# A change to a kernel

A Trainium2 kernel in raw Bass. Each change is traced through the code before it is run; then its result is given, and at the end why.

## The inputs

From the reference program:

~~~python
D_MODEL = 1024
BATCH = 1
SEQ = 512
DEPTH = 1
DEC_BATCH = 8
DEC_SEQ = 8
PAST_LEN = 2048
PAGE_SIZE = 128
D_INNER = 2 * D_MODEL
SSD_HEAD_DIM = 64
SSD_HEADS = D_INNER // SSD_HEAD_DIM
SSD_GROUPS = 8
SSD_STATE = 128
SSD_CONV = 4
SSD_CHUNK = 128
CONV_DIM = D_INNER + 2 * SSD_GROUPS * SSD_STATE
ATT_HEADS = 16
ATT_HEAD_DIM = 64
KV_HEADS = 4
GQA_REP = ATT_HEADS // KV_HEADS
ATT_WIDTH = ATT_HEADS * ATT_HEAD_DIM
KV_WIDTH = KV_HEADS * ATT_HEAD_DIM
MOBA_BLOCK = 256
MOBA_TOPK = 3
Q_BLOCK = 128
ROT_DIM = ATT_HEAD_DIM // 4
ROPE_THETA = 500000.0
MEM_TOKENS = 256
MEM_HEADS = 4
MEM_HEAD_DIM = 256
MEM_WIDTH = MEM_HEADS * MEM_HEAD_DIM
D_FF = 2816
FFN_CONV = 3
N_BRANCH = 3
RMS_EPS = 1e-6
NEG_INF = -1e30
IN_SPLITS = (D_INNER, CONV_DIM, SSD_HEADS, ATT_WIDTH, KV_WIDTH, KV_WIDTH, MEM_WIDTH, N_BRANCH * D_MODEL)
D_IN_PROJ = D_INNER + CONV_DIM + SSD_HEADS + ATT_WIDTH + 2 * KV_WIDTH + MEM_WIDTH + N_BRANCH * D_MODEL
~~~

The reference program's inputs, by name, type and shape:

~~~text
x_prompt: float32 [1, 512, 1024]
x_sample: float32 [8, 8, 1024]
cache_k: float32 [1, 160, 128, 4, 64]
cache_v: float32 [1, 160, 128, 4, 64]
cache_mem_k: float32 [1, 8, 256, 4, 256]
cache_mem_v: float32 [1, 8, 256, 4, 256]
state_ssm: float32 [1, 8, 32, 64, 128]
state_conv: float32 [1, 8, 3, 4096]
state_ffn_conv: float32 [1, 8, 2, 5632]
page_table: int32 [8, 16]
mem_prompt: float32 [1, 256, 1024]
norm1_w: float32 [1, 1024]
w_in: float32 [1, 1024, 11808]
ssd_conv_w: float32 [1, 4, 4096]
ssd_conv_b: float32 [1, 4096]
dt_bias: float32 [1, 32]
a_log: float32 [1, 32]
d_skip: float32 [1, 32]
ssd_norm_w: float32 [1, 2048]
mem_norm_w: float32 [1, 1024]
w_mem_kv: float32 [1, 1024, 2048]
w_ssd_out: float32 [1, 2048, 1024]
w_attn_out: float32 [1, 1024, 1024]
w_mem_out: float32 [1, 1024, 1024]
w_o: float32 [1, 1024, 1024]
norm2_w: float32 [1, 1024]
w_up: float32 [1, 1024, 5632]
ffn_conv_w: float32 [1, 3, 5632]
ffn_conv_b: float32 [1, 5632]
w_down: float32 [1, 2816, 1024]
final_norm_w: float32 [1024]
~~~

## The kernel

This version passes the check below. Parts that the changes do not touch are left out, as marked.

~~~python
from collections import namedtuple
from contextlib import ExitStack
import numpy as np
import concourse.bass as bass
from concourse import mybir
F32 = mybir.dt.float32
F32R = mybir.dt.float32r
ALU = mybir.AluOpType
ACT = mybir.ActivationFunctionType
AX = mybir.AxisListType.X
P = 128
D = 1024
KT = D // P
SEQ = 512
NB, DT = 8, 8
TS = NB * DT
T = SEQ + TS
HALF = T // 2
CH = SEQ // P
HEADS = 32
GROUPS = 8
GH = HEADS // GROUPS
SCONV, FCONV = 4, 3
# ... lines 24 to 33 left out
PAST, PAGE = 2048, 128
NPG = PAST // PAGE
MEM = 256
EPS = 1e-6
NEG = -1e30
def offsets(parts):
    at, out = 0, {}
# ... lines 41 to 44 left out
CST, CST_W = offsets([
# ... lines 46 to 48 left out
CST_A = CST["rot"][0]
FEA, FEA_W = offsets([
# ... lines 51 to 67 left out
FFN_PIECES = (8, 8, 6)
class Chain:
    def __init__(self, eng, sem):
        self.e, self.sem, self.base, self.i, self.per, self.local = eng, sem, 0, None, 0, 0
# ... lines 72 to 79 left out
        self.base, self.local, self.i, self.per = self.base + self.local, 0, i, per
# ... lines 81 to 84 left out
def build_program(nc, io):
    ctx = ExitStack()
    with ctx:
        def sb(name, shape, dt=F32):
            return ctx.enter_context(nc.sbuf_tensor(name, shape, dt))
        def stage_sb(stack, name, shape, dt=F32):
            return stack.enter_context(nc.sbuf_tensor(name, shape, dt))
        def sem(name):
            return ctx.enter_context(nc.semaphore(name))
        cst = sb("cst", [P, CST_A])
        fea = sb("fea", [P, FEA_W])
        xn_hi, xn_lo = sb("xn_hi", [P, KT, T], F32R), sb("xn_lo", [P, KT, T], F32R)
        y_hi, y_lo = sb("y_hi", [P, KT, T], F32R), sb("y_lo", [P, KT, T], F32R)
        merged = sb("merged", [P, KT, T])
# ... lines 99 to 106 left out
        def c_(name, p=P):
            at, w = CST[name]
            return cst[0:p, at:at + w] if at < CST_A else cst_b[0:p, at - CST_A:at - CST_A + w]
# ... lines 110 to 112 left out
        ident, ones = c_("ident"), c_("ones")
        dps = ctx.enter_context(nc.psum_tensor("dps", [P, 2, 2, 512], F32))
        psA = ctx.enter_context(nc.psum_tensor("psA", [P, 512], F32))
        psLE = ctx.enter_context(nc.psum_tensor("psLE", [P, 2, 512], F32))
        psL, psE = psLE[:, 0, :], psLE[:, 1, :]
        psY = ctx.enter_context(nc.psum_tensor("psY", [P, 512], F32))
# ... lines 119 to 121 left out
        dense_full = [sem("dense_full0"), sem("dense_full1")]
        dense_free = [sem("dense_free0"), sem("dense_free1")]
# ... lines 124 to 129 left out
        def stage_end(e, own):
            ended[own] += 1
            count = ended[own]
            e.drain().then_inc(stage_done[own], 1)
            for other in range(3):
                e.wait_ge(stage_done[other], count)
        def from_one(count):
            return count + 1
        def two(ap):
            return ap.rearrange("p (h c) -> p h c", h=2)
        def slot(n0, u, i=0, nb=0):
            return (n0 + u) % 2, (n0 + u) // 2 + i * (nb // 2)
        def pe_dense(pe, tile, hi, lo, nk=KT, width=T, ready=None, part=None):
            par, k0 = tile
            first, end = part or (0, nk)
            if first == 0:
                pe.wait_ge(w_split[par], from_one(k0 + 1))
                pe.wait_ge(dense_free[par], k0)
            spans = [(0, 0, width)] if width <= 512 and width != T else [(0, 0, HALF), (1, HALF, HALF)]
            for k in range(first, end):
                if ready:
                    pe.wait_ge(ready[0], ready[1] + k)
                wh, wl = w_hi[:, par, k * P:(k + 1) * P], w_lo[:, par, k * P:(k + 1) * P]
                for j, (w, a) in enumerate(((wh, hi), (wh, lo), (wl, hi))):
                    for b, c0, cw in spans:
                        mm = pe.matmul(dps[:, par, b, 0:cw], w, a[:, k, c0:c0 + cw],
                                       start=(k == 0 and j == 0), stop=(k == nk - 1 and j == 2))
            if end == nk:
                mm.then_inc(dense_full[par], 1)
        nstream = [0]
        def take(count):
            n = nstream[0]
            nstream[0] += count
            return n
# ... lines 164 to 166 left out
        def norm_stage(name, src, wname, hi, lo, width=T, ready={}, plain=None, summed=None, meanwhile=None):
# ... lines 168 to 290 left out
        def cols(ap2, off, w=1):
            return ap2[:, bass.ds(off, w)]
# ... lines 293 to 724 left out
        dt_e, dt_l, dt_t, dt_f = (sem(f"dt_{k}") for k in ("exp", "ln", "tr", "full"))
# ... lines 726 to 844 left out
        def merge_stage(name):
            st = ExitStack()
            gth = stage_sb(st, f"{name}_gth", [P, 2, T])
            tmp = stage_sb(st, f"{name}_tmp", [P, 2, T])
            st.close()
            n0 = take(2 * KT)
            before = merges[0] * KT
            merges[0] += 1
            def pe_f(pe):
                with pe.Fori(0, KT // 2) as i:
                    for u in range(4):
                        gate = u % 2 == 0
                        pe_dense(pe, slot(n0, u, i, 4), xn_hi if gate else y_hi, xn_lo if gate else y_lo)
            def act_f(act):
                with act.Fori(0, KT // 2) as i:
                    for u in (0, 2):
                        par, k0 = slot(n0, u, i, 4)
                        act.wait_ge(merged_done, i * 2 + before)
                        act.wait_ge(dense_full[par], from_one(k0 + 1))
                        act.activation(two(gth[:, u // 2, :]), dps[:, par, :, 0:HALF], ACT.Tanh, scale=0.5).then_inc(dense_free[par], 1)
            def dve_f(dve):
                link = chains["dve"]
                with dve.Fori(0, KT // 2) as i:
                    link.enter(i, 2)
                    for j in range(2):
                        gp, gk = slot(n0, 2 * j, i, 4)
                        par, k0 = slot(n0, 2 * j + 1, i, 4)
                        mv = merged[:].rearrange("p k t -> p (k t)")[:, bass.ds((i * 2 + j) * T, T)]
                        dve.wait_ge(dense_free[gp], gk + 1)
                        dve.wait_ge(dense_full[par], from_one(k0 + 1))
                        ps = dps[:, par, :, 0:HALF]
                        dve.scalar_tensor_tensor(two(tmp[:, j, :]), two(gth[:, j, :]), 1.0, ps, ALU.add, ALU.mult).then_inc(dense_free[par], 1)
                        dve.wait_ge(dense_free[par], k0 + 1)
                        link(dve.tensor_tensor(mv, mv, tmp[:, j, :], ALU.add))
                        dve.sem_inc(merged_done, 1)
                link.leave(KT // 2)
            return Stage(pe_f, act_f, dve_f)
        def merge_first():
# ... lines 883 to 899 left out
            def dve_f(dve):
# ... lines 901 to 904 left out
                dve.wait_ge(dense_free[par], k0 + 1)
                for m in range(KT):
                    par, k0 = MIXER_AT["late", 0, m]
                    mv, t = merged[:, m, :], tmp[:, m % 2, :]
                    dve.wait_ge(dense_full[par], from_one(k0 + 1))
                    dve.tensor_tensor(two(t), two(mv), dps[:, par, :, 0:HALF], ALU.add).then_inc(dense_free[par], 1)
                    dve.wait_ge(dense_free[par], k0 + 1)
                    dve.scalar_tensor_tensor(mv, gates[m], 1.0, t, ALU.add, ALU.mult).then_inc(merged_done, 1)
            return Stage(pe_f, act_f, dve_f)
        merge0 = merge_first()
# ... lines 915 to 924 stand in the diff
        raw, ropet = ps_("raw", [P, T]), ps_("ropet", [P, T])
        ident_r, causal_r = ps_("ident_r", [P, P], F32R), ps_("causal_r", [P, P], F32R)
        k_hi, k_lo = ps_("k_hi", [P, 2, SEQ], F32R), ps_("k_lo", [P, 2, SEQ], F32R)
        keys_only = ExitStack()
        vs = stage_sb(keys_only, "vs", [P, 2, T])
# ... lines 930 to 938 left out
        vt_full, vt_copied = sem("vt_full"), sem("vt_copied")
        kv_out, cst_b_in = sem("kv_out"), sem("cst_b_in")
        n_kv = take(4)
        def rope(dve, link, dst, n_done, n_rot, banks=psLE):
            dve.wait_ge(rot_full, n_rot)
            dve.tensor_tensor(two(ropet[:]), two(c_("sin")), banks[:, :, 0:HALF], ALU.mult)
            link(dve.tensor_tensor(dst, raw[:], c_("cos"), ALU.mult))
            dve.tensor_tensor(dst, dst, ropet[:], ALU.add).then_inc(rope_done, 1)
            dve.wait_ge(rope_done, n_done)
        def pe_rot(pe, src, mat, done, banks=psLE):
            for b in range(2):
                mm = pe.matmul(banks[:, b, 0:HALF], mat, src[:, b * HALF:(b + 1) * HALF], start=True, stop=True)
            mm.then_inc(done, 1)
        def pe_kv(pe):
            def rotated(j):
                par, k0 = slot(n_kv, j)
                pe.wait_ge(dense_free[par], k0 + 1)
# ... lines 956 to 960 left out
            pe_dense(pe, slot(n_kv, 2), xn_hi, xn_lo)
            rotated(1)
            pe_dense(pe, slot(n_kv, 3), xn_hi, xn_lo)
            par, k0 = slot(n_kv, 3)
            pe.wait_ge(dense_free[par], k0 + 1)
            for c in range(CH):
                bank = psA if c < 2 else psY
                for j in range(2):
# ... lines 969 to 976 stand in the diff
                act.wait_ge(rope_done, j + 1)
                act.activation(k_hi[:, j, :], ks[:, j, 0:SEQ], ACT.Copy).then_inc(khi_ready, 1)
            def value(u):
                par, k0 = slot(n_kv, u)
                act.wait_ge(dense_full[par], from_one(k0 + 1))
                act.activation(two(vs[:, u - 2, :]), dps[:, par, :, 0:HALF], ACT.Copy).then_inc(dense_free[par], 1)
            act.dma_start(cst_b[:], io["cst"][:, CST_A:CST_W]).then_inc(cst_b_in, 16)
            for u in range(2):
                par, k0 = slot(n_kv, u)
                act.wait_ge(dense_full[par], from_one(k0 + 1))
                if u:
                    act.wait_ge(rope_done, 1)
                act.activation(two(raw[:]), dps[:, par, :, 0:HALF], ACT.Copy).then_inc(dense_free[par], 1)
# ... lines 990 to 993 left out
            for u in (2, 3):
                par, k0 = slot(n_kv, u)
                act.wait_ge(dense_free[par], k0 + 1)
            act.dma_start(io["kv_t"][:, 2:4, :], vs[:]).then_inc(kv_out, 16)
            act.dma_start(io["kv_t"][:, 0:2, :], ks[:]).then_inc(kv_out, 16)
            act.wait_ge(kv_out, 32)
        def dve_kv(dve):
# ... lines 1001 to 1004 left out
            dve.tensor_copy(causal_r[:], c_("causal")).then_inc(masks_ready, 1)
            for j in range(2):
                rope(dve, link, ks[:, j, :], j + 1, j + 1)
            for j in range(2):
                dve.wait_ge(khi_ready, j + 1)
                dve.tensor_tensor(k_lo[:, j, :], ks[:, j, 0:SEQ], k_hi[:, j, :].bitcast(F32), ALU.subtract).then_inc(klo_ready, 1)
            dve.wait_ge(vt_full, 1)
# ... lines 1012 to 1018 stand in the diff
        yhi_ready, ylo_ready = sem("yhi_ready"), sem("ylo_ready")
        qhi_ready, qlo_ready, qbd_done = sem("qhi_ready"), sem("qlo_ready"), sem("qbd_done")
        def pair_bank(t, i):
            return psLE if i % 2 == 0 else dps[:, slot(n_q, t)[0]]
# ... lines 1023 to 1033 left out
        def pe_rotate(pe, t):
            par, k0 = slot(n_q, t)
            pe.wait_ge(dense_free[par], k0 + 1)
            pe_rot(pe, raw, c_("rot"), rot_full, dps[:, par])
        def pe_scores_q(pe, t, i):
            bank, q, j = pair_bank(t, i), t % 2, t // 4
# ... lines 1040 to 1044 left out
            for n, (a, b) in enumerate(((q_hi2, k_hi), (q_lo2, k_hi), (q_hi2, k_lo))):
                for hh in range(2):
                    rows = slice(hh * 64, hh * 64 + 64)
# ... lines 1048 to 1103 left out
        def act_exp_q(act, t, i):
            act.wait_ge(s_max, t * CH + i + 1)
            for hh in range(2):
                ins = act.activation(probs(i)[:, hh, :], pair_bank(t, i)[:, hh, 0:(i + 1) * P], ACT.Exp, bias=nmax[:, i, hh:hh + 1],
                                     accum_out=psum_[:, i, hh:hh + 1])
            ins.then_inc(s_exp, 1)
        def act_turned(act, t, i):
            for n, heads in enumerate(turn_groups(i)):
                act.wait_ge(t_full, turns_before(t, i) + n + 1)
                dst = prob_t[:, heads[0]:heads[-1] + 1, 0:i + 1, i * P:(i + 1) * P]
                src = psA[:, 0:len(heads) * (i + 1) * P].rearrange("p (h k q) -> p h k q", h=len(heads), q=P)
# ... lines 1115 to 1144 left out
        def dve_sample_q(dve, t):
            j, u = t // 4, t % 4
            for g in range(2):
                rows, col = slice(g * 64, g * 64 + 64), g * 32 + u * DT
# ... lines 1149 to 1159 left out
        def dve_y_q(dve, t):
            dve.wait_ge(yhi_ready, t + 1)
            dve.tensor_tensor(y_lo[:, t, 0:SEQ], psY[:], y_hi[:, t, 0:SEQ].bitcast(F32), ALU.subtract).then_inc(ylo_ready, 1)
        def dve_q(dve):
# ... lines 1164 to 1184 left out
                    dve_sample_q(dve, t + 1)
            dve_norm_q(dve, link, KT - 1, 3)
            dve_y_q(dve, KT - 1)
# ... lines 1188 to 1401 stand in the diff
        vm = ms("vm", [P, 2, D])
        kc = ms("kc", [P, NB, 2, MEM])
        vc = ms("vc", [P, NB, 2, MEM])
# ... lines 1405 to 1408 left out
        normm = norm_stage("normm", memx, "memn", y_hi, y_lo, width=MEM, ready={0: ((mem_in, 16),)})
# ... lines 1410 to 1413 left out
        def pe_mem(pe):
# ... lines 1415 to 1418 left out
            for par in range(2):
                pe.wait_ge(dense_free[par], (n_mem + 2 * KT) // 2 if (n_mem % 2 == 0) else (n_mem + 2 * KT + 1 - par) // 2)
            for kt in range(2):
                for j in range(KT):
# ... lines 1423 to 1425 left out
                    bank = psA if r % 2 == 0 else psY
# ... lines 1427 to 1443 left out
        def dve_mem(dve):
            for r in range(4):
                dve.wait_ge(vmt_full, r + 1)
                bank = psA if r % 2 == 0 else psY
# ... lines 1448 to 1469 left out
        def pe_scores_h(pe, h, i):
            bank = h_bank(i)
            if i == "sample":
# ... lines 1473 to 1476 left out
                for half in range(2):
                    for kt in range(2):
                        for r in range(4):
                            rows, at = quarter(half, r)
# ... lines 1481 to 1667 left out
        def dve_residual(dve, n0, link=None, done=None):
# ... lines 1669 to 1759 left out
        def ffn_part(j0, count, first, ahead):
            skip = 0 if first else 1
# ... lines 1762 to 1765 left out
            done = norm_count[0] * KT
# ... lines 1767 to 1803 left out
        yt = stage_sb(fo_, "yt", [P, KT, T])
# ... lines 1805 to 1808 left out
        def act_out(act):
            act.dma_start(io["ftails"], ftails[:].rearrange("p n k -> p (n k)")).then_inc(out_done, 16)
            for part in range(4):
                act.wait_ge(norm_sems[5], y_from + 2 * part + 2)
                at = slice(2 * part, 2 * part + 2)
                act.dma_start(io["y_t"][:, at, :], yt[:, at, :]).then_inc(out_done, 16)
# ... lines 1815 to 1824 stand in the diff
            pool.sem_inc(w_taken, 1)
            pool.tensor_scalar(w_hi[:, par, :], w_raw[:, par, :], 1.0, 1.0, ALU.mult, ALU.mult).then_inc(w_hi_done, 1)
            pool.wait_ge(w_hi_done, i * 2 + (par + 1))
            for piece in range(4):
# ... lines 1829 to 1863 stand in the diff
            norm1.pe(pe)
            pe_dense(pe, MIXER_AT["dt", 0, 0], xn_hi, xn_lo, ready=(norm_lo, 1))
            stage_end(pe, 0)
# ... lines 1867 to 1869 left out
            stage_end(pe, 0)
            pe_kv(pe)
            stage_end(pe, 0)
# ... lines 1873 to 1880 stand in the diff
            stage_end(pe, 0)
            pe_mem(pe)
            stage_end(pe, 0)
            pe_h(pe)
            stage_end(pe, 0)
            merge2.pe(pe)
            stage_end(pe, 0)
# ... lines 1888 to 1898 left out
        def _(act):
            act.sem_inc(f_hi, 1)
# ... lines 1901 to 1903 left out
            stage_end(act, 1)
            act_dt(act)
            act_mixer(act)
# ... lines 1907 to 1922 stand in the diff
            act_mem(act)
            stage_end(act, 1)
            act_h(act)
            stage_end(act, 1)
            merge2.act(act)
            stage_end(act, 1)
# ... lines 1929 to 1939 left out
        def _(dve):
            dve.sem_inc(f_a, 1)
            dve.sem_inc(f_conv, 1)
            chains["dve"] = Chain(dve, dve_step)
            norm1.dve(dve)
            stage_end(dve, 2)
# ... lines 1946 to 1948 left out
            stage_end(dve, 2)
            dve_kv(dve)
            stage_end(dve, 2)
# ... lines 1952 to 1959 stand in the diff
            dve_mem(dve)
            stage_end(dve, 2)
            dve_h(dve)
            stage_end(dve, 2)
            merge2.dve(dve)
            stage_end(dve, 2)
# ... lines 1966 to 1975 left out
def weight_stream(w_in, w_ssd_out, w_attn_out, w_mem_kv, w_mem_out, w_o, w_up, w_down):
    tiles = []
    def add(w, column, row=0):
        tile = np.zeros((D, P), w.dtype)
        block = w[row:row + D, column:column + P]
        tile[:block.shape[0], :block.shape[1]] = block
        tiles.append(tile.reshape(KT, P, P).transpose(1, 0, 2).reshape(P, D))
# ... lines 1983 to 1987 left out
    gate_at = qm_at + D
# ... lines 1989 to 1994 left out
    across = np.concatenate([heads_across(t) for t in range(KT)])
    def branch(number, w):
        for m in range(KT):
            add(w_in, gate_at + number * D + m * P)
            add(w, m * P)
    for kind, g, m in MIXER:
        if kind == "dt":
            add(w_in, dt_at)
        elif kind == "in":
            add(w_in, in_columns(g)[m])
        elif kind == "gate":
            add(w_in, gate_at + m * P)
        else:
            add(w_ssd_out, m * P, 0 if kind == "out" else D)
    for column in (k_at, k_at + P, v_at, v_at + P):
        add(w_in, column)
# ... lines 2011 to 2017 stand in the diff
        add(w_in, qm_at + m * P)
    branch(2, w_mem_out)
# ... lines 2020 to 2022 left out
    for piece, count in enumerate(FFN_PIECES):
        first, last = piece == 0, piece == len(FFN_PIECES) - 1
        for _ in range(count + first - last):
# ... lines 2026 to 2031 left out
def constants():
    out = np.zeros((P, CST_W), np.float32)
    def put(name, a):
        at, _ = CST[name]
        out[:a.shape[0], at:at + a.shape[1]] = a
    i, s, e, b = np.arange(P), np.arange(TS), np.arange(DT), np.arange(NB)
    same = s[:, None] // DT == s[None] // DT
# ... lines 2039 to 2045 left out
    rot, swap = np.zeros((P, P)), np.zeros((P, P))
# ... lines 2047 to 2053 left out
    at = np.arange(2 * TS - DT)[None] - (TS - DT)
# ... lines 2055 to 2059 left out
    cos, sin = np.ones((P, T)), np.zeros((P, T))
    for row in (0, 8, 64, 72):
# ... lines 2062 to 2069 left out
def per_feature(inp):
    out = np.zeros((P, FEA_W), np.float32)
    def put(name, a):
        at, _ = FEA[name]
# ... lines 2074 to 2077 left out
    def rows(a, tiles):
# ... lines 2079 to 2116 left out
    arrays, io = {}, {}
# ... lines 2118 to 2120 left out
        io[name] = nc.dram_tensor(f"{name}_dram", a.shape, mybir.dt.from_np(a.dtype), kind="ExternalInput").ap()
    for name, shape in outs.items():
        io[name] = nc.dram_tensor(f"{name}_dram", shape, F32, kind="ExternalOutput").ap()
# ... lines 2124 to 2142 left out
~~~

## The check

Each version is built for the chip and then run in the instruction-level simulator with its race detector on. The run must end, and the outputs must be finite and agree with the reference within bounds. A version can fail by a data race, a semaphore race, a deadlock, NaN or inf, wrong values, a read of memory that it has not written, or a refusal by the build. The simulator fills memory that was never written with NaN and refuses most reads of bytes that still belong to an earlier tile.

## Change 1, to the kernel above

~~~diff
--- before.py
+++ after.py
@@ -915,10 +915,9 @@
         att = ExitStack()
         as_ = lambda n, s, d=F32: stage_sb(att, n, s, d)
         ks = as_("ks", [P, 2, T])
-        v_new = as_("v_new", [TS, 256])
+        v_new = as_("v_new", [P, 256])
         cst_b = as_("cst_b", [P, CST_W - CST_A])
         qbd = as_("qbd", [P, 2, NB, 64])
-        ys = as_("ys", [64, 16, TS])
         pro = ExitStack()
         ps_ = lambda n, s, d=F32: stage_sb(pro, n, s, d)
         v_tok = ps_("v_tok", [P, CH, 256])
@@ -969,8 +968,9 @@
                     mm = pe.transpose(bank[:, (c % 2) * 256 + j * P:(c % 2) * 256 + (j + 1) * P], vs[:, j, c * P:(c + 1) * P], ident)
             mm.then_inc(vt_full, 1)
             pe.wait_ge(vt_copied, 1)
-            for j in range(2):
-                mm = pe.transpose(psA[0:TS, j * P:(j + 1) * P], vs[:, j, SEQ:T], ident)
+            for half in range(2):
+                for j in range(2):
+                    mm = pe.matmul(psA[half * TS:half * TS + TS, j * P:(j + 1) * P], vs[:, j, SEQ:T], ident, start=True, stop=True)
             mm.then_inc(vt_full, 1)
         def act_kv(act):
             def key_high(j):
@@ -1012,7 +1012,7 @@
             dve.tensor_copy(v_tok[:, 0:2, :], psA[:].rearrange("p (c f) -> p c f", c=2))
             dve.tensor_copy(v_tok[:, 2:4, :], psY[:].rearrange("p (c f) -> p c f", c=2)).then_inc(vt_copied, 1)
             dve.wait_ge(vt_full, 2)
-            dve.tensor_copy(v_new[:], psA[0:TS, 0:256]).then_inc(vt_copied, 1)
+            dve.tensor_copy(v_new[:], psA[:, 0:256]).then_inc(vt_copied, 1)
         n_q = take(KT)
         s_full, s_max, s_exp, p_norm = sem("s_full"), sem("s_max"), sem("s_exp"), sem("p_norm")
         t_full, t_copied, pv_full = sem("t_full"), sem("t_copied"), sem("pv_full")
@@ -1188,214 +1188,292 @@
             dve.wait_ge(ylo_ready, KT)
             dve.wait_ge(qbd_done, KT)
         n_pages_at = nstream[0]
+        n_gate1, n_late1 = take(KT), take(KT)
+        CHUNKS = NPG // 4
+        STEPS_S = NB * CHUNKS
         sam = ExitStack()
         sa = lambda n, s, d=F32: stage_sb(sam, n, s, d)
+        kpg = [None] + [sa(f"kpg{c}", [P, 4, 256]) for c in range(1, CHUNKS)]
+        vpg = sa("vpg", [P, CHUNKS, 4, 256])
+        pt_s = sa("pt_s", [P, 2, 4, P])
+        own, pt_own, own_out, prod = sa("own", [P, NB, TS]), sa("pt_own", [P, CH, P]), sa("own_out", [P, 2, NB // 2 * 64]), sa("prod", [P, 8, 64])
+        gates1 = sa("gates1", [P, KT, T])
+        nbm, ssum, gs = sa("nbm", [P, NB, 9]), sa("ssum", [P, NB, 9]), sa("gs", [P, NB, 8])
+        cmp1, cmp2, rank, skip = sa("cmp1", [P, 8, 8]), sa("cmp2", [P, 8, 8]), sa("rank", [P, 8]), sa("skip", [P, 8])
+        nm, factor, share, total = sa("nm", [P, 1]), sa("factor", [P, 9]), sa("share", [P, 9]), sa("total", [P, 2])
+        red, yo = sa("red", [P, 64]), sa("yo", [P, 64])
         ptab = sa("ptab", [1, NB * NPG], mybir.dt.int32)
-        kpg = sa("kpg", [P, 2, 4, 256])
-        vpg = sa("vpg", [P, 4, 4, 256])
-        sc = sa("sc", [P, 2, PAST + TS])
-        pt_s = sa("pt_s", [P, NPG, P])
-        pt_own = sa("pt_own", [TS, P])
-        qb = sa("qb", [P, 2, 64])
-        gs, bmx, cmp1, cmp2 = sa("gs", [P, 8]), sa("bmx", [P, 9]), sa("cmp1", [P, 8, 8]), sa("cmp2", [P, 8, 8])
-        rank, bias, nm, ssum = sa("rank", [P, 8]), sa("bias", [P, 9]), sa("nm", [P, 1]), sa("ssum", [P, 9])
-        total = sa("total", [P, 2])
-        yf = pt_s[:, 0:CH, :].rearrange("p c (k t) -> p (c k) t", k=2)
-        yo = sa("yo", [P, 64])
-        def yf_flat(r0, r1):
-            return by_pair(pt_s[r0:r1, 0:CH, :].rearrange("p c (k t) -> p (c k t)", k=2))
+        kpg[0] = sa("kpg0", [P, 4, 256])
+        tables = cst_b[:, CST["cos"][0] - CST_A:CST["cos"][0] - CST_A + 2 * T].rearrange("p (u t) -> p u t", u=2)
+        sc = tables[:, :, 0:512]
         sam.close(); att.close()
-        k_landed, v_landed = ([sem(f"{k}_landed{slot_}") for slot_ in range(n)] for k, n in (("k", 2), ("v", 4)))
-        pt_in, b_qb, b_s, b_sc, b_own, b_bias, b_exp = (sem(f"b_{k}") for k in ("pt", "qb", "s", "sc", "own", "bias", "exp"))
-        b_t, b_tc, b_pv, b_yo, b_vused, b_yt, b_ys = (sem(f"b_{k}") for k in ("t", "tc", "pv", "yo", "vused", "yt", "ys"))
-        sw_s, sw_y = sem("sw_s"), sem("sw_y")
-        sam_start = sem("sam_start")
-        def load_pages(dma, b, c, buf, src, landed, used, count):
-            _, pages = nc.values_load_multi_w_load_instructions(ptab[0:1, bass.ds(b * NPG + c * 4, 4)], engines=(dma.engine,),
+        k_landed, v_landed = ([sem(f"{k}_landed{slot_}") for slot_ in range(CHUNKS)] for k in "kv")
+        pt_in, sam_start = sem("pt_in"), sem("sam_start")
+        b_s, b_sum, b_exp, b_t, b_tc, b_vused = (sem(f"b_{k}") for k in ("s", "sum", "exp", "t", "tc", "vused"))
+        b_rank, b_factor, b_taken, b_yo, b_out, b_yhi, b_ylo = (
+            sem(f"b_{k}") for k in ("rank", "factor", "taken", "yo", "out", "yhi", "ylo"))
+        own_s, own_ready, own_exp, own_t, own_tc, own_pv, own_done = (
+            sem(f"own_{k}") for k in ("s", "ready", "exp", "t", "tc", "pv", "done"))
+        gate1_done = sem("gate1_done")
+        def load_pages(dma, n, buf, src, landed, used, count):
+            _, pages = nc.values_load_multi_w_load_instructions(ptab[0:1, n * 4:n * 4 + 4], engines=(dma.engine,),
                                                                 min_val=0, max_val=src.shape[0] - 1)
-            dma.wait_ge(used, count)
+            if count > 0:
+                dma.wait_ge(used, count)
             for k in range(4):
-                dma.dma_start(buf[:, c % len(landed), k, :], src[bass.ds(pages[k], 1), :, :].rearrange("o p f -> (o p) f")).then_inc(landed[c % len(landed)], 16)
-        def sp_keys(sp):
+                dma.dma_start(buf[:, k, :], src[bass.ds(pages[k], 1), :, :].rearrange("o p f -> (o p) f")).then_inc(landed, 16)
+        def load_keys(dma, n):
+            load_pages(dma, n, kpg[n % CHUNKS], io["k_pages"], k_landed[n % CHUNKS], b_s, n - CHUNKS + 1)
+        def load_values(dma, n):
+            load_pages(dma, n, vpg[:, n % CHUNKS], io["v_pages"], v_landed[n % CHUNKS], b_vused, n - CHUNKS + 1)
+        def sp_pages(sp):
             sp.wait_ge(sam_start, 1)
             sp.dma_start(ptab[:], io["page_table"]).then_inc(pt_in, 16)
             sp.wait_ge(pt_in, 16)
-            with sp.Fori(0, NB) as b:
-                for c in range(4):
-                    load_pages(sp, b, c, kpg, io["k_pages"], k_landed, b_s, from_one(b * 5 + (c - 1 if c >= 2 else 0)))
+            load_keys(sp, 0)
+            sp.wait_ge(sam_start, 2)
+            for b in range(NB):
+                for c in range(CHUNKS):
+                    if b or c:
+                        load_keys(sp, b * CHUNKS + c)
+                    if c == 2:
+                        load_tile(sp, n_gate1 + b + 2)
+                load_values(sp, b * CHUNKS + 3)
         def pool_values(pool):
             pool.wait_ge(pt_in, 16)
-            with pool.Fori(0, NB) as b:
-                for c in range(4):
-                    load_pages(pool, b, c, vpg, io["v_pages"], v_landed, b_vused, b * 4 + (c + 1))
-        own_sc = dps[:, 1, 1, 0:TS]
-        def pe_scores(pe, b, c):
-            if c == CHUNKS:
-                pe.wait_ge(b_own, b)
+            pool.wait_ge(sam_start, 2)
+            for b in range(NB):
+                for c in range(3):
+                    load_values(pool, b * CHUNKS + c)
+                    if b and c == 1:
+                        split_tile(pool, n_gate1 + b + 1)
+        spare = slot(n_gate1, 1)[0]
+        own_score = dps[:, spare, 0, :].rearrange("p (b t) -> p b t", b=NB)
+        own_turn = dps[:, spare, 1, :]
+        def pe_own_scores(pe):
+            for b in range(NB):
                 for m in range(2):
-                    mm = pe.matmul(dps[m * 64:m * 64 + 64, 1, 1, 0:TS], qb[:, m, :], ks[:, m, SEQ:T], start=True, stop=True)
-                mm.then_inc(b_s, 1)
-                return
-            if c == 0:
-                pe.wait_ge(b_qb, b + 1)
-            pe.wait_ge(k_landed[c % 2], b * 128 + (c // 2 + 1) * 64)
-            pe.wait_ge(b_sc, b * 4 + (c - 1 if c >= 2 else 0))
+                    mm = pe.matmul(dps[m * 64:m * 64 + 64, spare, 0, b * TS:(b + 1) * TS], qbd[:, m, b, :], ks[:, m, SEQ:T],
+                                   start=True, stop=True)
+            mm.then_inc(own_s, 1)
+        def pe_own_turns(pe):
+            pe.wait_ge(own_exp, 1)
+            for i in range(CH):
+                mm = pe.transpose(own_turn[:, i * P:(i + 1) * P], own[:].rearrange("p b t -> p (b t)")[:, i * P:(i + 1) * P], ident)
+            mm.then_inc(own_t, 1)
+        def pe_own_values(pe):
+            pe.wait_ge(own_tc, 1)
+            for b in range(NB):
+                rows = slice(b % 2 * TS, b % 2 * TS + TS)
+                for kv in range(4):
+                    at = slice(kv * 32, kv * 32 + 32)
+                    mm = pe.matmul(dps[at, spare, b % 2, b // 2 * 64:(b // 2 + 1) * 64], pt_own[rows, b // 2, at], v_new[rows, kv * 64:kv * 64 + 64],
+                                   start=True, stop=True)
+            mm.then_inc(own_pv, 1)
+        def pe_scores(pe, n):
+            pe.wait_ge(k_landed[n % CHUNKS], (n // CHUNKS + 1) * 64)
+            if n >= 2:
+                pe.wait_ge(b_exp, n - 1)
             for m in range(2):
-                mm = pe.matmul(psLE[m * 64:m * 64 + 64, c % 2, :].rearrange("p (k t) -> p k t", k=4), qb[:, m, :],
-                               kpg[:, c % 2, :, m * P:(m + 1) * P], start=True, stop=True)
+                mm = pe.matmul(psLE[m * 64:m * 64 + 64, n % 2, :].rearrange("p (k t) -> p k t", k=4), qbd[:, m, n // CHUNKS, :],
+                               kpg[n % CHUNKS][:, :, m * P:(m + 1) * P], start=True, stop=True)
             mm.then_inc(b_s, 1)
-        def pe_turn(pe, b, q, c):
-            if c == CHUNKS:
-                pe.wait_ge(b_tc, b * 5 + 3)
-                pe.matmul(psA[0:TS, 0:P], sc[:, q, PAST:], ident, start=True, stop=True).then_inc(b_t, 1)
-                return
-            if c == 0:
-                pe.wait_ge(b_exp, b + 1)
-            pe.wait_ge(b_tc, b * 5 + (c - 1 if c >= 2 else 0))
-            bank = psA if c % 2 == 0 else psY
+        def pe_turn(pe, n):
+            pe.wait_ge(b_exp, n + 1)
+            if n:
+                pe.wait_ge(b_tc, n)
             for k in range(4):
-                mm = pe.transpose(bank[:, k * P:(k + 1) * P], sc[:, q, (c * 4 + k) * P:(c * 4 + k + 1) * P], ident)
+                mm = pe.transpose(psA[:, k * P:(k + 1) * P], sc[:, n % 2, k * P:(k + 1) * P], ident)
             mm.then_inc(b_t, 1)
-        def pe_values(pe, b, c):
-            out = [dps[kv * 32:kv * 32 + 32, 0, 0, 0:64] for kv in range(4)]
-            pe.wait_ge(b_tc, b * 5 + (c + 1))
-            if c == CHUNKS:
+        def pe_values(pe, n):
+            b, c = divmod(n, CHUNKS)
+            pe.wait_ge(b_tc, n + 1)
+            pe.wait_ge(v_landed[c], b * 64 + 64)
+            if c == 0 and b:
+                pe.wait_ge(b_taken, b)
+            for k in range(4):
+                blk = (c * 4 + k) // 2
                 for kv in range(4):
-                    mm = pe.matmul(out[kv], pt_own[:, kv * 32:kv * 32 + 32], v_new[:, kv * 64:kv * 64 + 64], start=False, stop=True)
-                mm.then_inc(b_pv, 1)
-                return
-            if c == 0:
-                pe.wait_ge(b_yo, b)
-            pe.wait_ge(v_landed[c], b * 64 + 64)
-            for k in range(4):
-                for kv in range(4):
-                    mm = pe.matmul(out[kv], pt_s[:, c * 4 + k, kv * 32:kv * 32 + 32], vpg[:, c, k, kv * 64:kv * 64 + 64],
-                                   start=(c == 0 and k == 0), stop=False)
+                    at = slice(kv * 32, kv * 32 + 32)
+                    mm = pe.matmul(psY[at, blk * 64:(blk + 1) * 64], pt_s[:, n % 2, k, at], vpg[:, c, k, kv * 64:kv * 64 + 64],
+                                   start=(k % 2 == 0), stop=(k % 2 == 1))
             mm.then_inc(b_vused, 1)
-        CHUNKS = NPG // 4
-        out_t = dps[0:64, 1, 0, 0:P]
+        def out_bank(b):
+            return slot(n_gate1, min(b, NB - 2))
         def pe_out(pe, b):
+            par, k0 = out_bank(b)
             pe.wait_ge(b_yo, b + 1)
-            pe.matmul(out_t, yo[:], ident, start=True, stop=True).then_inc(b_yt, 1)
-        def pe_both(pe, b, q, ahead=True, first=False):
-            for step in range(CHUNKS + 3):
-                if step == 1 and not first:
+            pe.wait_ge(dense_free[par], k0 + 1)
+            if b == NB - 1:
+                pe.wait_ge(b_ylo, b)
+            for g in range(2):
+                own_heads = ident.rearrange("p (m g r) -> p m g r", m=2, g=2)[:, :, g, :]
+                mm = pe.matmul(dps[g * 64:g * 64 + 64, par, 0, 0:64].rearrange("p (m r) -> p m r", m=2), yo[:], own_heads,
+                               start=True, stop=True)
+            mm.then_inc(b_out, 1)
+        def pe_gate1(pe, i, part):
+            if part == 0 and i == 1:
+                pe.wait_ge(own_done, 1)
+            if part == 0 and i >= 2:
+                pe.wait_ge(b_ylo, i - 1)
+            pe_dense(pe, slot(n_gate1, i), xn_hi, xn_lo, part=(part * 2, part * 2 + 2))
+        def pe_s(pe):
+            pe_own_scores(pe)
+            for n in range(STEPS_S + 2):
+                b, c = divmod(n, CHUNKS)
+                if n < STEPS_S:
+                    pe_scores(pe, n)
+                if c == 3 and b >= 1:
                     pe_out(pe, b - 1)
-                if ahead and step <= CHUNKS:
-                    pe_scores(pe, b + 1, step)
-                if 1 <= step <= CHUNKS + 1:
-                    pe_turn(pe, b, q, step - 1)
-                if step >= 2:
-                    pe_values(pe, b, step - 2)
-        def act_scores(act, b, q, c):
-            act.wait_ge(b_s, from_one(b * 5 + (c + 1)))
-            act.activation(sc[:, q, c * 512:(c + 1) * 512], psLE[:, c % 2, :], ACT.Copy).then_inc(b_sc, 1)
-        def act_exp(act, b, q):
-            act.wait_ge(b_bias, b + 1)
-            for n in range(8):
-                act.activation(sc[:, q, n * 256:(n + 1) * 256], sc[:, q, n * 256:(n + 1) * 256], ACT.Exp, bias=bias[:, n:n + 1],
-                               accum_out=ssum[:, n:n + 1])
-            act.activation(sc[:, q, PAST:], sc[:, q, PAST:], ACT.Exp, bias=nm[:, 0:1], accum_out=ssum[:, 8:9]).then_inc(b_exp, 1)
-        def act_values(act, b, c):
-            if c == 0:
-                act.wait_ge(b_pv, b)
-            act.wait_ge(b_t, b * 5 + (c + 1))
-            if c < CHUNKS:
-                bank = psA if c % 2 == 0 else psY
-                act.activation(pt_s[:, 4 * c:4 * c + 4, :], bank[:].rearrange("p (k r) -> p k r", k=4), ACT.Copy).then_inc(b_tc, 1)
-                return
-            act.activation(pt_own[:], psA[0:TS, 0:P], ACT.Copy).then_inc(b_tc, 1)
-        def act_both(act, b, q, ahead=True):
-            act_exp(act, b, q)
-            for step in range(CHUNKS + 2):
-                if ahead and step < CHUNKS:
-                    act_scores(act, b + 1, 1 - q, step)
-                if step >= 1:
-                    act_values(act, b, step - 1)
-        def dve_queries(dve, b):
-            dve.tensor_copy(qb[:], qbd[:].rearrange("p m b c -> p m (b c)")[:, :, bass.ds(b * 64, 64)]).then_inc(b_qb, 1)
-        def dve_scores(dve, link, b, q):
-            for c in range(4):
-                dve.wait_ge(b_sc, b * 4 + (c + 1))
-                blk = sc[:, q, c * 512:(c + 1) * 512].rearrange("p (n k) -> p n k", n=2)
-                link(dve.tensor_reduce(gs[:, 2 * c:2 * c + 2], blk, AX, ALU.add))
-                link(dve.tensor_reduce(bmx[:, 2 * c:2 * c + 2], blk, AX, ALU.max))
-            dve.wait_ge(b_s, from_one(b * 5 + 5))
-            mask = cols(cst_b, CST["own"][0] - CST_A + (TS - DT) - b * DT, TS)
-            dve.tensor_tensor(sc[:, q, PAST:], own_sc, mask, ALU.add).then_inc(b_own, 1)
-            dve.wait_ge(b_own, b + 1)
-            link(dve.tensor_reduce(bmx[:, 8:9], sc[:, q, PAST:], AX, ALU.max))
-            gm = gs[:].rearrange("p (o m) -> p o m", o=1).to_broadcast([P, 8, 8])
-            gn = gs[:].rearrange("p (n o) -> p n o", o=1).to_broadcast([P, 8, 8])
-            link(dve.tensor_tensor(cmp1[:], gm, gn, ALU.is_gt))
+                if b < NB - 1:
+                    pe_gate1(pe, b, c)
+                if n >= STEPS_S:
+                    pe_gate1(pe, NB - 1, c)
+                if n == 1:
+                    pe_own_turns(pe)
+                if 1 <= n <= STEPS_S:
+                    pe_turn(pe, n - 1)
+                if n == 3:
+                    pe_own_values(pe)
+                if n >= 2:
+                    pe_values(pe, n - 2)
+            pe_gate1(pe, NB - 1, 2)
+            pe_out(pe, NB - 1)
+            pe_gate1(pe, NB - 1, 3)
+            pe.wait_ge(b_ylo, NB)
+            for m in range(KT):
+                pe_dense(pe, slot(n_late1, m), y_hi, y_lo)
+        def act_exp(act, n):
+            b, c = divmod(n, CHUNKS)
+            act.wait_ge(b_sum, n + 1)
+            if n >= 2:
+                act.wait_ge(b_t, n - 1)
+            for j in range(2):
+                at = slice(j * 256, j * 256 + 256)
+                blk = 2 * c + j
+                ins = act.activation(sc[:, n % 2, at], psLE[:, n % 2, at], ACT.Exp, bias=nbm[:, b, blk:blk + 1],
+                                     accum_out=ssum[:, b, blk:blk + 1])
+            ins.then_inc(b_exp, 1)
+        def act_turned_s(act, n):
+            act.wait_ge(b_t, n + 1)
+            if n >= 2:
+                act.wait_ge(b_vused, n - 1)
+            act.activation(pt_s[:, n % 2].rearrange("p k r -> p (k r)"), psA[:], ACT.Copy).then_inc(b_tc, 1)
+        def act_factor(act, b):
+            act.wait_ge(b_rank, b + 1)
+            act.activation(factor[:], nbm[:, b, :], ACT.Exp, bias=nm[:, 0:1], scale=-1.0).then_inc(b_factor, 1)
+        def out_of(b):
+            return dps[:, out_bank(b)[0], 0, 0:64].rearrange("p (k t) -> p k t", k=KT)
+        def sample_of(y, b):
+            return y[:, :, SEQ + b * DT:SEQ + (b + 1) * DT]
+        def act_y_s(act, b):
+            act.wait_ge(b_out, b + 1)
+            act.activation(sample_of(y_hi, b), out_of(b), ACT.Copy).then_inc(b_yhi, 1)
+        def act_gate1(act, i):
+            par, k0 = slot(n_gate1, i)
+            act.wait_ge(dense_full[par], from_one(k0 + 1))
+            act.activation(two(gates1[:, i, :]), dps[:, par, :, 0:HALF], ACT.Tanh, scale=0.5).then_inc(dense_free[par], 1)
+        def act_s(act):
+            act.sem_inc(sam_start, 1)
+            act.wait_ge(own_ready, 1)
+            act.activation(own[:], own[:], ACT.Exp).then_inc(own_exp, 1)
+            for n in range(STEPS_S + 1):
+                b, c = divmod(n, CHUNKS)
+                if c == 0 and b:
+                    act_factor(act, b - 1)
+                if c == 3 and b:
+                    act_y_s(act, b - 1)
+                if n < STEPS_S:
+                    act_exp(act, n)
+                if n == 1:
+                    act.wait_ge(own_t, 1)
+                    act.activation(pt_own[:].rearrange("p i r -> p (i r)"), own_turn, ACT.Copy).then_inc(own_tc, 1)
+                if n:
+                    act_turned_s(act, n - 1)
+                if n == 3:
+                    act.wait_ge(own_pv, 1)
+                    act.activation(own_out[:], dps[:, spare, :, 0:NB // 2 * 64], ACT.Copy).then_inc(own_done, 1)
+                if c == 3 and b < NB - 1:
+                    act_gate1(act, b)
+            act_y_s(act, NB - 1)
+            act_gate1(act, NB - 1)
+            act.wait_ge(b_ylo, NB)
+        def dve_own(dve, link):
+            dve.wait_ge(own_s, 1)
+            for b in range(NB):
+                mask = cols(cst_b, CST["own"][0] - CST_A + (TS - DT) - b * DT, TS)
+                ins = dve.tensor_tensor(own[:, b, :], own_score[:, b, :], mask, ALU.add)
+            link(ins)
+            link(dve.tensor_reduce(nbm[:, :, 8], own[:], AX, ALU.max, negate=True))
+            dve.tensor_tensor(own[:], own[:], nbm[:, :, 8:9].to_broadcast([P, NB, TS]), ALU.add).then_inc(own_ready, 1)
+        def dve_scores(dve, n):
+            b, c = divmod(n, CHUNKS)
+            dve.wait_ge(b_s, n + 1)
+            blk = psLE[:, n % 2, :].rearrange("p (n k) -> p n k", n=2)
+            dve.tensor_reduce(nbm[:, b, 2 * c:2 * c + 2], blk, AX, ALU.max, negate=True)
+            dve.tensor_reduce(gs[:, b, 2 * c:2 * c + 2], blk, AX, ALU.add).then_inc(b_sum, 1)
+        def dve_rank(dve, link, b):
+            gm = gs[:, b:b + 1, :].to_broadcast([P, 8, 8])
+            gn = gs[:, b, :].rearrange("p (n o) -> p n o", o=1).to_broadcast([P, 8, 8])
+            dve.wait_ge(b_sum, b * CHUNKS + CHUNKS)
+            dve.tensor_tensor(cmp1[:], gm, gn, ALU.is_gt)
             link(dve.tensor_tensor(cmp2[:], gm, gn, ALU.is_equal))
             link(dve.tensor_tensor(cmp2[:], cmp2[:], c_("blk_lt").rearrange("p (n m) -> p n m", n=8), ALU.mult))
             link(dve.tensor_tensor(cmp1[:], cmp1[:], cmp2[:], ALU.add))
             link(dve.tensor_reduce(rank[:], cmp1[:], AX, ALU.add))
-            link(dve.tensor_scalar(bias[:, 0:8], rank[:], 3.0, NEG, ALU.is_ge, ALU.mult))
-            link(dve.tensor_tensor(bmx[:, 0:8], bmx[:, 0:8], bias[:, 0:8], ALU.add))
-            link(dve.tensor_reduce(nm[:], bmx[:], AX, ALU.max, negate=True))
-            dve.tensor_scalar(bias[:, 0:8], bias[:, 0:8], nm[:, 0:1], None, ALU.add).then_inc(b_bias, 1)
-        def dve_norm(dve, link, b):
-            dve.wait_ge(b_exp, b + 1)
-            link(dve.tensor_reduce(total[:, 0:1], ssum[:], AX, ALU.add))
+            link(dve.tensor_scalar(skip[:], rank[:], 3.0, -NEG, ALU.is_ge, ALU.mult))
+            dve.wait_ge(b_exp, b * CHUNKS + CHUNKS)
+            link(dve.tensor_tensor(nbm[:, b, 0:8], nbm[:, b, 0:8], skip[:], ALU.add))
+            dve.tensor_reduce(nm[:], nbm[:, b, :], AX, ALU.min).then_inc(b_rank, 1)
+        def dve_factor(dve, link, b):
+            dve.wait_ge(b_factor, b + 1)
+            link(dve.tensor_tensor(share[:], factor[:], ssum[:, b, :], ALU.mult))
+            link(dve.tensor_reduce(total[:, 0:1], share[:], AX, ALU.add))
             link(dve.reciprocal(total[:, 1:2], total[:, 0:1]))
-        def dve_values(dve, b):
-            dve.wait_ge(b_pv, b + 1)
-            dve.tensor_scalar(yo[:], dps[:, 0, 0, 0:64], total[:, 1:2], None, ALU.mult).then_inc(b_yo, 1)
-        def dve_out(dve, b):
-            dve.wait_ge(b_yt, b + 1)
-            dve.tensor_copy(ys[:, :, bass.ds(b * DT, DT)], out_t.rearrange("p (h t) -> p h t", h=16)).then_inc(b_ys, 1)
-        def pe_s(pe):
-            pe.sem_inc(b_vused, 4)
-            for c in range(CHUNKS + 1):
-                pe_scores(pe, 0, c)
-            pe_both(pe, 0, 0, first=True)
-            for b in range(1, NB - 1):
-                pe_both(pe, b, b % 2)
-            pe_both(pe, NB - 1, 1, ahead=False)
-            pe_out(pe, NB - 1)
-            pe.wait_ge(b_ys, NB)
-            pe.matmul(by_pair(psL[:]), c_("swap", 64), heads_of(1), start=True, stop=True).then_inc(sw_s, 1)
-        def by_pair(ap):
-            return ap.rearrange("p (j u t) -> p j u t", j=2, u=4)
-        def heads_of(g):
-            return ys[:].rearrange("p (j g u) t -> p j g u t", j=2, g=2)[:, :, g, :, :]
-        def act_s(act):
-            act.sem_inc(sam_start, 1)
-            for c in range(CHUNKS):
-                act_scores(act, 0, 0, c)
-            for b in range(NB - 1):
-                act_both(act, b, b % 2)
-            act_both(act, NB - 1, 1, ahead=False)
-            act.wait_ge(sw_y, 1)
-            act.activation(y_hi[:, :, SEQ:T], yf, ACT.Copy).then_inc(yhi_ready, 1)
+            link(dve.tensor_scalar(factor[:], factor[:], total[:, 1:2], None, ALU.mult))
+        def dve_join(dve, link, b):
+            dve.wait_ge(b_vused, b * CHUNKS + CHUNKS)
+            dve.tensor_tensor(prod[:], psY[:].rearrange("p (n d) -> p n d", n=8),
+                              factor[:, 0:8].rearrange("p (n o) -> p n o", o=1).to_broadcast([P, 8, 64]), ALU.mult).then_inc(b_taken, 1)
+            dve.wait_ge(b_taken, b + 1)
+            link(dve.tensor_reduce(red[:], prod[:].rearrange("p n d -> p d n"), AX, ALU.add))
+            if b == 0:
+                dve.wait_ge(own_done, 1)
+            if b:
+                dve.wait_ge(b_out, b)
+            dve.scalar_tensor_tensor(yo[:], own_out[:, b % 2, b // 2 * 64:(b // 2 + 1) * 64], factor[:, 8:9], red[:], ALU.mult, ALU.add).then_inc(b_yo, 1)
+        def dve_y_s(dve, b):
+            dve.wait_ge(b_yhi, b + 1)
+            dve.tensor_tensor(sample_of(y_lo, b), out_of(b), sample_of(y_hi, b).bitcast(F32), ALU.subtract).then_inc(b_ylo, 1)
         def dve_s(dve):
             link = chains["dve"]
-            dve_queries(dve, 0)
-            dve_scores(dve, link, 0, 0)
-            dve_queries(dve, 1)
-            dve_norm(dve, link, 0)
-            dve_scores(dve, link, 1, 1)
-            dve_values(dve, 0)
-            for b in range(1, NB - 1):
-                dve_queries(dve, b + 1)
-                dve_norm(dve, link, b)
-                dve_out(dve, b - 1)
-                dve_scores(dve, link, b + 1, (b + 1) % 2)
-                dve_values(dve, b)
-            dve_norm(dve, link, NB - 1)
-            dve_out(dve, NB - 2)
-            dve_values(dve, NB - 1)
-            dve_out(dve, NB - 1)
-            dve.wait_ge(b_ys, NB)
-            dve.wait_ge(sw_s, 1)
-            dve.tensor_copy(yf_flat(0, 64), heads_of(0))
-            dve.tensor_copy(yf_flat(64, P), by_pair(psL[64:P])).then_inc(sw_y, 1)
-            dve.wait_ge(sw_y, 1)
-            dve.wait_ge(yhi_ready, KT + 1)
-            link(dve.tensor_tensor(y_lo[:, :, SEQ:T], yf, y_hi[:, :, SEQ:T].bitcast(F32), ALU.subtract))
-        merge1 = merge_stage("m1")
+            dve_own(dve, link)
+            for n in range(STEPS_S + 2):
+                b, c = divmod(n, CHUNKS)
+                if n < STEPS_S:
+                    dve_scores(dve, n)
+                if n == 2:
+                    dve.wait_ge(own_exp, 1)
+                    link(dve.tensor_reduce(ssum[:, :, 8], own[:], AX, ALU.add))
+                if c == 0 and b:
+                    dve_factor(dve, link, b - 1)
+                if c == 1 and b:
+                    dve_join(dve, link, b - 1)
+                if c == 3 and b:
+                    dve_y_s(dve, b - 1)
+                if c == 3:
+                    dve_rank(dve, link, b)
+            dve_y_s(dve, NB - 1)
+            for i in range(KT):
+                gp, gk = slot(n_gate1, i)
+                par, k0 = slot(n_late1, i)
+                mv, t = merged[:, i, :], tables[:, i % 2, :]
+                dve.wait_ge(dense_free[gp], gk + 1)
+                dve.wait_ge(dense_full[par], from_one(k0 + 1))
+                dve.scalar_tensor_tensor(two(t), two(gates1[:, i, :]), 1.0, dps[:, par, :, 0:HALF], ALU.add, ALU.mult).then_inc(dense_free[par], 1)
+                dve.wait_ge(dense_free[par], k0 + 1)
+                dve.tensor_tensor(mv, mv, t, ALU.add).then_inc(gate1_done, 1)
+            dve.wait_ge(gate1_done, KT)
         mm_ = ExitStack()
         ms = lambda n, s, d=F32: stage_sb(mm_, n, s, d)
         km = ms("km", [P, KT, MEM])
@@ -1815,10 +1893,11 @@
         final_waits = [(ssm_out, GROUPS * 32), (kv_out, 32), (memkv_out, 32), (out_done, 96)]
         block = ctx.enter_context(nc.Block())
         n_tiles = nstream[0]
-        ahead_of_pages = (n_pages_at + 2) // 2
         def load(sp, i, par):
             sp.wait_ge(w_split[par], from_one(i))
             sp.dma_start(w_raw[:, par, :], io["wstream"][bass.ds(i * 2 + par, 1), :, :].rearrange("o p c -> (o p) c")).then_inc(w_landed[par], 16)
+        def load_tile(sp, n):
+            load(sp, n // 2, n % 2)
         def split(pool, i, par):
             pool.wait_ge(dense_full[par], from_one(i))
             pool.wait_ge(w_landed[par], i * 16 + 16)
@@ -1829,35 +1908,32 @@
                 at = slice(piece * D // 4, (piece + 1) * D // 4)
                 ins = pool.tensor_tensor(w_lo[:, par, at], w_raw[:, par, at], w_hi[:, par, at].bitcast(F32), ALU.subtract)
             ins.then_inc(w_split[par], 1)
+        def split_tile(pool, n):
+            split(pool, n // 2, n % 2)
+        def stream(eng, one, first, end):
+            if first % 2:
+                one(eng, first // 2, 1)
+            with eng.Fori((first + 1) // 2, end // 2) as i:
+                for par in range(2):
+                    one(eng, i, par)
+            if end % 2:
+                one(eng, end // 2, 0)
         @block.sync
         def _(sp):
-            with sp.Fori(0, ahead_of_pages) as i:
-                for par in range(2):
-                    load(sp, i, par)
-            sp_keys(sp)
-            with sp.Fori(ahead_of_pages, n_tiles // 2) as i:
-                for par in range(2):
-                    load(sp, i, par)
-            if n_tiles % 2:
-                load(sp, n_tiles // 2, 0)
+            stream(sp, load, 0, n_gate1 + 2)
+            sp_pages(sp)
+            stream(sp, load, n_gate1 + 2 + NB, n_tiles)
             for written, count in final_waits:
                 sp.wait_ge(written, count)
         @block.gpsimd
         def _(pool):
             pool.sem_inc(w_split[0], 1)
             pool.sem_inc(w_split[1], 1)
-            with pool.Fori(0, ahead_of_pages) as i:
-                for par in range(2):
-                    split(pool, i, par)
+            stream(pool, split, 0, n_gate1 + 2)
             pool_values(pool)
-            with pool.Fori(ahead_of_pages, n_tiles // 2) as i:
-                for par in range(2):
-                    split(pool, i, par)
-            if n_tiles % 2:
-                split(pool, n_tiles // 2, 0)
+            stream(pool, split, n_gate1 + 1 + NB, n_tiles)
         @block.tensor
         def _(pe):
-            pe.sem_inc(b_s, 1)
             pe.sem_inc(dense_full[0], 1)
             pe.sem_inc(dense_full[1], 1)
             pe.wait_ge(cst_in, 16)
@@ -1873,8 +1949,6 @@
             pe_q(pe)
             stage_end(pe, 0)
             pe_s(pe)
-            stage_end(pe, 0)
-            merge1.pe(pe)
             stage_end(pe, 0)
             normm.pe(pe)
             pe_dense(pe, slot(n_mem, 0), y_hi, y_lo, width=MEM, ready=mem_ready)
@@ -1907,16 +1981,15 @@
             merge0.act(act)
             act_states_out(act)
             stage_end(act, 1)
+            act.sem_inc(sam_start, 1)
             act_kv(act)
             stage_end(act, 1)
             act_q(act)
             stage_end(act, 1)
             act_s(act)
-            stage_end(act, 1)
             act.dma_start(memx[:], io["mem_t"]).then_inc(mem_in, 16)
             load_head(act, 0, kc, io["mem_kt"], kc_in)
             load_head(act, 0, vc, io["mem_v"], vc_in)
-            merge1.act(act)
             stage_end(act, 1)
             normm.act(act)
             stage_end(act, 1)
@@ -1952,8 +2025,6 @@
             dve_q(dve)
             stage_end(dve, 2)
             dve_s(dve)
-            stage_end(dve, 2)
-            merge1.dve(dve)
             stage_end(dve, 2)
             normm.dve(dve)
             stage_end(dve, 2)
@@ -2011,7 +2082,10 @@
     w_q = w_in[:, q_at:q_at + D][:, across]
     for m in range(KT):
         add(w_q, m * P)
-    branch(1, w_attn_out[across])
+    for m in range(KT):
+        add(w_in, gate_at + D + m * P)
+    for m in range(KT):
+        add(w_attn_out[across], m * P)
     for m in range(2 * KT):
         add(w_mem_kv, m * P)
     for m in range(KT):
~~~

### Trace

1. The hunks, in order.
 - `v_new` grows to 128 partitions; `ys` goes.
 - `pe_kv` writes the sample values twice, into `psA` partitions 0-63 and 64-127; `dve_kv` copies all 128.
 - The sample stage is rewritten: `kpg`, `vpg`, `pt_s`, `own`, `gates1` and small tiles; `sc` and `tables` alias the cos/sin part of `cst_b`; new `b_*`, `own_*`, `gate1_done`; banks `dps`, `psLE`, `psA`, `psY`.
 - `merge1` goes; its gate and output tiles run inside the stage.
 - SP and Pool streams split around single tiles; `b_s` loses its initial increment; `sam_start` is raised twice.
 - ACT's prefetch of `memx`, `kc`, `vc` follows `act_s` with no `stage_end` between.
 - The weight stream becomes eight gates, then eight outputs.

2. `v_new`. The matmul with `lhsT = vs[:, j, SEQ:T]` and `ident` gives [64,128] at partitions 0 and 64. PE waits `vt_copied` 1, carried by the last DVE copy, so `psA` is free. `vt_full` 2 precedes the 128-partition copy. Every byte of `v_new` is written.

3. Own block. Own scores fill `dps[:, spare, 0]` in eight 64-column pieces; `own_s` gates DVE. DVE masks, takes a negated max and adds it; `own_ready` gates ACT's exp; `own_exp` gates the four transposes into `spare, 1`; `own_t` and `own_tc` follow. Do the value matmuls with K=64 at rows 0 and 64 meet in one bank? The Trainium skill's PSUM page says two row tiles must not write one bank at once. The output is `dps[at, spare, b % 2, ...]` and the rows are `b % 2 * TS`, so each row tile has its own bank. DVE's bank 0 reads ended before `own_ready`, ACT's bank 1 read before `own_tc`. Closed.

4. Page buffers. Keys 0-3 carry no wait (`n - 3 <= 0`) and fill fresh buffers; key 4 waits `b_s >= 1`, which is score 0 done. Key 31 waits 28, score 27, its buffer's last user. Values 4 wait `b_vused >= 1`. PE waits for 64 per round on each landed semaphore, and the next four loads come only after use, so rounds do not mix. Dropping `from_one` matches dropping `pe.sem_inc(b_s, 1)`.

5. Score pipeline. `psLE[n % 2]`: PE waits `b_exp >= n - 1`, exp n-2; ACT waits `b_sum` n+1, after both DVE reads. `sc[n % 2]`: exp n waits `b_t >= n - 1`, turn n-2. `psA`: turn n waits `b_tc >= n`. `pt_s[n % 2]`: copy n waits `b_vused >= n - 1`. Steps 0, 1, 17 and 31 all hold.

6. `psY`. Each block has `start` on its even page and `stop` on the odd one, with the four kv outputs in four quadrants. A later start clears only the bits of finished groups. Values 4b wait `b_taken` b, and join b-1 raises that after its only PSUM read. Closed.

7. Softmax merge. `nbm` holds minus the block max, plus 1e30 when rank is at least 3. `nm` is its minimum, minus the global max. `exp(-nbm + nm)` is exp(block max - global max), zero for skipped blocks. `share` multiplies by `ssum`; column 8 comes from DVE's own reduction at n=2. ACT's next write to `factor` waits `b_rank` b+1, raised after join b-1 on the in-order DVE queue. The math agrees with the old one.

8. Output. `pe_out` gives out[g*64+d, (m,r)] = yo[m*64+g*32+r, d]; with r = u*8+t the tile is m*4+u, as `dve_sample_q` splits t into `t // 4, t % 4`. `out_bank(b)` is tile b's bank after `dense_free`; gate i waits `b_ylo >= i-1`, output i-2 consumed. Output 7 reuses tile 6's bank after `b_ylo >= 7` while gate 7 is open in the other bank. Closed.

9. Is there a cycle? Take b=3. SP loads keys 12-14, then tile n_gate1+5, which needs the split of n_gate1+3; Pool does that at b=2 after gate 1 ends at PE step 7. Gate 3 at step 12 needs that same split. Values 15 on SP wait `b_vused >= 12`, PE step 13, whose inputs are already loaded. At step 15 ACT's `act_y_s(2)` needs `pe_out(2)`, which needs join 2 at DVE step 13 and so values 11 at PE step 13. Tail: PE finishes values 31 at step 33, join 7 follows, then `pe_out(7)`, `act_y_s(7)`, `dve_y_s(7)`, and only then the late tiles. No cycle.

10. Tile counts. SP: up to n_gate1+1, singles +2..+9, stream from +10. Pool: up to +1, singles +2..+8, stream from +9. `stream` handles both parities. The weight list has the same order.

11. Late merge. `tables` is overwritten after `dve_y_s(7)`, which follows all turns. `gates1[:, i]` waits `dense_free[gp] >= gk + 1`. Late tile 0 waits `b_ylo` NB and gate 6's free. `t` is read only after `dense_free[par] >= k0 + 1`. Removing `merge1` removes its eight `merged_done` increments and also its `merges[0] += 1`, so `merge2` still agrees.

12. Early `kpg0` and `ptab`. These load during the q stage, while `pro` tiles are live. They stand last in `sam`, about 61,000 bytes above its base. The printed `pro` and `keys_only` tiles come to 26,624 bytes; the rest is left out. `sam_start` 1 follows the mixer's `stage_end`. No overlap is shown.

13. Prefetch without a stage end. ACT ends with `act.wait_ge(b_ylo, NB)`, so only `gates1`, `tables` and `merged` are live. `kc` and `vc` lie at 16,384 to 49,152 bytes from the base, if `mm_` starts where `att` did. `tables` lies inside `cst_b`, from 5,632 bytes, below `kc` unless `cst_b` is far wider than its known parts; `km` and `vm` cover that range and are filled in a later stage. `gates1` starts 40,960 bytes above `sam`, which starts at 9,728 plus `cst_b`; with about 6.5 KB there, near 57,000, past `vc`. Where `memx` lies is left out; directly after `vc` it would end at 57,344, so the margin is thin and undecided.

14. Space and build. `sam` reaches about 66 KB against roughly 51 before, less 4 KB of `ys`; the total cannot be formed. Page registers are now requested in 40 unrolled calls on SP and 24 on Pool; the Trainium skill does not say how they are freed. The PSUM operands are legal: one PSUM input for each DVE instruction, none for Pool.

15. Weighing. No printed line fails. The riskiest access is the prefetch beside `gates1`, closed for `kc` and `vc` by the offsets and for the rest of `sam` by `act.wait_ge(b_ylo, NB)`. What remains is the unseen place of `memx`, the space and the registers. The forecast is that it passes, with a race on `gates1` as the next likeliest result.

Verdict before the run: it passes the check (chance of passing: 66 in 100).

### Result

The version passed the check. It also gave the right result on a Trainium2 chip.

## Why change 1 passed

A near version failed with a data race:

~~~text
PsumBankConflict: PSUM bank conflict (core 0): PE WRITE(dps) and the earlier PE WRITE(dps) both use PSUM bank 0, partitions 0-31, and nothing orders them: the earlier instruction is PE instruction #5558 and engine PE is only synchronized with PE instructions through #5523. PSUM collision: two Tensor Engine matmuls from different row tiles (stationary operands at SBUF partitions 0 and 64, tiling mode 64x32) write the same PSUM bank quadrant (partitions 0-31 and 0-31) without ordering. The PE array runs different row tiles of one tiling mode concurrently; on trn2 this is NRT error 1004 (PSUM_COLLISION) at 4 or more fp32 columns per matmul and silently wrong sums at 1-2 columns.
[cut]
~~~

From that version to this one (the hunks that bear on the fault; one other is left out):

~~~diff
--- before.py
+++ after.py
@@ -1197,5 +1197,5 @@
         vpg = sa("vpg", [P, CHUNKS, 4, 256])
         pt_s = sa("pt_s", [P, 2, 4, P])
-        own, pt_own, own_out, prod = sa("own", [P, NB, TS]), sa("pt_own", [P, CH, P]), sa("own_out", [P, NB, 64]), sa("prod", [P, 8, 64])
+        own, pt_own, own_out, prod = sa("own", [P, NB, TS]), sa("pt_own", [P, CH, P]), sa("own_out", [P, 2, NB // 2 * 64]), sa("prod", [P, 8, 64])
         gates1 = sa("gates1", [P, KT, T])
         nbm, ssum, gs = sa("nbm", [P, NB, 9]), sa("ssum", [P, NB, 9]), sa("gs", [P, NB, 8])
@@ -1268,5 +1268,5 @@
                 for kv in range(4):
                     at = slice(kv * 32, kv * 32 + 32)
-                    mm = pe.matmul(dps[at, spare, 0, b * 64:(b + 1) * 64], pt_own[rows, b // 2, at], v_new[rows, kv * 64:kv * 64 + 64],
+                    mm = pe.matmul(dps[at, spare, b % 2, b // 2 * 64:(b // 2 + 1) * 64], pt_own[rows, b // 2, at], v_new[rows, kv * 64:kv * 64 + 64],
                                    start=True, stop=True)
             mm.then_inc(own_pv, 1)
@@ -1392,5 +1393,5 @@
                 if n == 3:
                     act.wait_ge(own_pv, 1)
-                    act.activation(own_out[:], own_score, ACT.Copy).then_inc(own_done, 1)
+                    act.activation(own_out[:], dps[:, spare, :, 0:NB // 2 * 64], ACT.Copy).then_inc(own_done, 1)
                 if c == 3 and b < NB - 1:
                     act_gate1(act, b)
@@ -1441,5 +1442,5 @@
             if b:
                 dve.wait_ge(b_out, b)
-            dve.scalar_tensor_tensor(yo[:], own_out[:, b, :], factor[:, 8:9], red[:], ALU.mult, ALU.add).then_inc(b_yo, 1)
+            dve.scalar_tensor_tensor(yo[:], own_out[:, b % 2, b // 2 * 64:(b // 2 + 1) * 64], factor[:, 8:9], red[:], ALU.mult, ALU.add).then_inc(b_yo, 1)
         def dve_y_s(dve, b):
             dve.wait_ge(b_yhi, b + 1)
~~~

The change could most easily have broken in `pe_own_values`. It multiplies K=64 slices at rows `b % 2 * TS`, so even `b` uses row tile 0 and odd `b` row tile 64. Each `kv` writes the same 32 partitions for every `b`.

The rule comes from the PSUM skill page and the message alike: two row tiles of one tiling mode must not write one PSUM bank quadrant unordered, even in different columns.

The near version wrote `dps[at, spare, 0, b * 64:(b + 1) * 64]`, so all eight values of `b` went to one bank. Its message names PE against PE on `dps`, stationary rows 0 and 64, mode 64x32, partitions 0-31. The likely pair is an even and an odd `b` at `kv` 0; the message does not give `b`.

This version writes `dps[at, spare, b % 2, b // 2 * 64:(b // 2 + 1) * 64]`, so each row tile has its own bank. The shape of `own_out`, the copy from `dps[:, spare, :, 0:NB // 2 * 64]` and the read in `dve_join` follow that layout.

Earlier uses of both banks are closed. DVE's reads of bank 0 precede `own_ready`, and `own_tc` is carried by ACT's read of bank 1. The version ran correctly on the chip; the near version on a chip is not run.

The trace in hindsight. The forecast was right. Step 3 decided it: it asked about K=64 row tiles and closed on `b % 2`, although step 15 ranked the prefetch as riskier.

Step 12, "26,624 bytes": the printed `pro` and `keys_only` tiles are `v_tok` 4,096, `raw` and `ropet` 4,608, `ident_r` and `causal_r` 1,024, `k_hi` and `k_lo` 8,192 and `vs` 4,608, in all 22,528.

Step 13, "only `gates1`, `tables` and `merged` are live": PE still reads `y_hi` and `y_lo` in the late tiles.

Steps 12 to 14 rested partly on left-out lines, and the 6.5 KB for `cst_b` was a guess. The build settles space and registers; the checked run shows no race from the early `kpg0` load or the prefetch beside `gates1`.

To carry over. When small-K matmuls take operands from different start rows, list row tile, tiling mode, bank and output quadrant for each call, and confirm that different row tiles of one tiling mode never write one bank quadrant without ordering, even in disjoint columns.
